# A change to a kernel

A Trainium2 kernel in Tile. Each change is traced through the code before it is run; then its result is given, and at the end why.

## The inputs

From the reference program:

~~~python
D_MODEL = 1024
BATCH = 1
SEQ = 512
DEPTH = 2
DEC_BATCH = 1
DEC_SEQ = 256
PAST_LEN = 128
N_MIXERS = 2
N_ATTN_LAYERS = (DEPTH + 1) // 2
N_CONV_LAYERS = DEPTH // 2
HEAD_DIM = 64
N_HEADS = D_MODEL // HEAD_DIM
N_KV_HEADS = N_HEADS // 4
Q_PER_KV = N_HEADS // N_KV_HEADS
WINDOW = 128
BLOCK = 128
N_BUCKETS = 32
MAX_DISTANCE = 128
CONV_WIDTH = 3
D_FF = 4 * D_MODEL
PLE_DIM = 256
EPS = 1e-6
NEG_INF = -1e30
kernel_name = "hybrid_swa_shortconv_encoder"
_drawn_inputs = setup_inputs
def setup_inputs(seed: int = 0) -> dict:
    key = jax.random.key(seed)
    ks = jax.random.split(key, 20)
    f32 = jnp.float32
    D = D_MODEL
    qkv_w = (N_HEADS + 2 * N_KV_HEADS) * HEAD_DIM
    def nrm(k, shape, scale):
        return jax.random.normal(k, shape, f32) * scale
    return {
        "x_prompt": nrm(ks[0], (BATCH, SEQ, D), 1.0),
        "x_sample": nrm(ks[1], (DEC_BATCH, DEC_SEQ, D), 1.0),
        "p_prompt": nrm(ks[2], (DEPTH, BATCH, SEQ, PLE_DIM), 1.0),
        "p_sample": nrm(ks[3], (DEPTH, DEC_BATCH, DEC_SEQ, PLE_DIM), 1.0),
        "rel_bias": nrm(ks[4], (N_BUCKETS, N_HEADS), 0.3),
        "attn_w_qkv": nrm(ks[5], (N_ATTN_LAYERS, D, qkv_w), D ** -0.5),
        "attn_w_o": nrm(ks[6], (N_ATTN_LAYERS, N_HEADS * HEAD_DIM, D), (N_HEADS * HEAD_DIM) ** -0.5),
        "attn_sink": nrm(ks[7], (N_ATTN_LAYERS, N_HEADS), 0.5),
        "conv_w_in": nrm(ks[8], (N_CONV_LAYERS, D, 3 * D), D ** -0.5),
        "conv_w": nrm(ks[9], (N_CONV_LAYERS, CONV_WIDTH, D), CONV_WIDTH ** -0.5),
        "conv_w_out": nrm(ks[10], (N_CONV_LAYERS, D, D), D ** -0.5),
        "mlp_w_up": nrm(ks[11], (DEPTH, D, D_FF), D ** -0.5),
        "mlp_w_down": nrm(ks[12], (DEPTH, D_FF, D), D_FF ** -0.5),
        "ple_w_gate": nrm(ks[13], (DEPTH, D, D), D ** -0.5),
        "ple_w_proj": nrm(ks[14], (DEPTH, PLE_DIM, D), PLE_DIM ** -0.5),
        "norm_mix": 1.0 + nrm(ks[15], (DEPTH, D), 0.05),
        "norm_mlp": 1.0 + nrm(ks[16], (DEPTH, D), 0.05),
        "norm_ple": 1.0 + nrm(ks[17], (DEPTH, D), 0.05),
        "final_norm": 1.0 + nrm(ks[18], (D,), 0.05),
    }
def setup_inputs(seed=0):
    import zlib
    import numpy as np
    out = dict(_drawn_inputs(seed))
    spreads = {}
    factors = {'attn_sink': 54.835, 'norm_ple': 6.243}
    for name, (base, spread) in spreads.items():
        noise = np.random.default_rng([zlib.crc32(name.encode()), seed]).standard_normal(out[name].shape)
        drawn = base * np.exp(spread * noise) if base else spread * noise
        out[name] = __import__('jax').numpy.asarray(drawn.astype(out[name].dtype))
    for name, factor in factors.items():
        out[name] = (out[name] * factor).astype(out[name].dtype)
    return out
~~~

## The kernel

This version passes the check below. Parts that the changes do not touch are left out, as marked.

~~~python
import itertools
from contextlib import ExitStack
import numpy as np
import concourse.bass as bass
import concourse.tile as tile
from concourse import mybir
from concourse._compat import with_exitstack
from concourse.masks import make_identity
F32 = mybir.dt.float32
F32R = mybir.dt.float32r
AF = mybir.ActivationFunctionType
ALU = mybir.AluOpType
PSUM = bass.MemoryType.PSUM
DRAM = bass.MemoryType.DRAM
P = 128
D = 1024
KB = D // P
SEQS = (512, 256)
T = sum(SEQS)
HEADS, KV, HD = 16, 4, 64
# ... lines 21 to 24 left out
CH = 1024
BM, BS, BO, BT, BL = 1, 3, 1, 2, 5
NA = 1
FG = 4
NG = FF // (FG * P)
H = T // 2
# ... lines 31 to 35 left out
def trunk_kernel(ctx: ExitStack, tc: tile.TileContext, a: dict, out: bass.AP):
# ... lines 37 to 40 left out
    slots = ctx.enter_context(tc.tile_pool(name="slots", bufs=1))
    wp = ctx.enter_context(tc.tile_pool(name="wp", bufs=2))
# ... lines 43 to 49 left out
    def tap(t, m):
        return vec[:, (7 + t) * KB + m : (7 + t) * KB + m + 1]
# ... lines 52 to 60 left out
    def split(hi, lo, src):
        first = act.activation(hi, src, AF.Copy)
        dve.tensor_tensor(lo, src, hi.bitcast(F32), ALU.subtract)
        return first.ins
    def fetch(src):
        raw = wp.tile([P, CH], F32, name="wraw", bufs=3)
        nc.sync.dma_start(raw[:, : src.shape[1]], src)
        return raw
    def weight(src, n, raw=None, tag="w"):
        m = CH if src is None else src.shape[1]
        if raw is None:
            raw = fetch(src)
        pool, bufs = (wp, 2) if tag == "w" else (more, 1)
        hi, lo = (pool.tile([P, CH], F32R, tag=f"{tag}{p}", name=f"{tag}{p}", bufs=bufs) for p in ("hi", "lo"))
        split(hi[:, :m], lo[:, :m], raw[:, :m])
        return blocks(hi[:, :m], n), blocks(lo[:, :m], n)
    BANKS = {"A": 4, "C": 2, "B": 2}
    def bank(tag, name):
        return psum.tile([P, 512], F32, tag=tag, name=name, bufs=BANKS[tag])
# ... lines 80 to 85 left out
    def both(name="mm", tag=None):
        return [t[:, :H] for t in fresh(name, 2, tag)]
    def pieces(ps):
        return [(t, H * i, H * i + H) for i, t in enumerate(ps)]
    def group2(ps, terms, first=True, last=True):
        n = len(terms)
        for i, (wh, wl, xh, xl) in enumerate(terms):
            for j, (w, x) in enumerate(((wh, xh), (wh, xl), (wl, xh))):
                for t, o, e in pieces(ps):
                    pe.matmul(t, lhsT=w, rhs=x[:, o:e], start=first and i == 0 and j == 0, stop=last and i == n - 1 and j == 2)
    def group(ps, terms, tokens=T):
# ... lines 97 to 108 left out
    more = None
    def slot(i, name, dt=F32R, n=T):
        return (slots if i < 32 else more).tile([P, n], dt, tag=f"S{i}", name=name)
    def big(name, dt=F32):
        nonlocal turn
        if more is None:
            return tmp.tile([P, T], dt, tag="t", name=name)
        turn += 1
        return tmp.tile([P, T], dt, tag=f"q{turn % 6}", name=name, bufs=1)
    def terms_of(w, xs, col=0):
        hi, lo = w
        c = slice(col, col + P)
        return [(wh[:, c], wl[:, c], xh, xl) for wh, wl, xh, xl in zip(hi, lo, *xs)]
# ... lines 122 to 124 left out
    class Norm:
        n = T
        def __init__(self, i, name, places, acc, rstd=None):
# ... lines 128 to 130 left out
        def block(self, m, xb):
            g = gain(self.i, m)
            hi, lo = (slot(self.places[8 * p + m], f"xs_{self.name}") for p in range(2))
            self.xs[0].append(hi[:])
            self.xs[1].append(lo[:])
            act.activation(hi[:], xb, AF.Copy, scale=g)
            dve.scalar_tensor_tensor(lo[:], xb, g, hi[:].bitcast(F32), ALU.mult, ALU.subtract)
            self.square(m, xb)
# ... lines 139 to 151 left out
        def acc_parts(self):
            ah, al = self.aside("ah", F32R), self.aside("al", F32R)
            self.last = split(ah, al, self.acc)
            return ah, al
        def table(self):
            if not self.ready:
                with tc.issue_after(self.last):
                    act.preload_act_table_set(EXP_LN)
            self.ready = True
        def sum_squares(self, psum, also=None, parts=None, tag=None):
            n = self.n
            ah, al = parts or self.acc_parts()
            terms = [(ones, ah), (ones, al)]
            if also is not None:
                sq = self.temp("sq")
                dve.tensor_tensor(sq, also, also, ALU.mult)
                terms.append((ones32, sq))
            if more is None:
                t = psum.tile([P, 1024], F32, tag="mm", name="ss")
                out = [(t[:, :512], 0, 512), (t[:, 512:n], 512, n)]
            else:
                out = pieces(both("ss", tag)) if n == T else [(fresh("ss")[:, :n], 0, n)]
            for t, o, e in out:
                for i, (w, z) in enumerate(terms):
                    pe.matmul(t, lhsT=w[:], rhs=z[:, o:e], start=i == 0, stop=i == len(terms) - 1)
            return out
        def rstd(self, psum, ss=None):
            for step in self.rstd_steps(psum, ss):
                step()
            return self.r
        def rstd_steps(self, psum, ss=None):
            n = self.n
            if ss is None:
                ss = self.sum_squares(psum)
# ... lines 186 to 198 left out
                    self.r = stat.tile([P, n], F32, tag="rstd", name=f"rstd_{self.name}")[:]
# ... lines 200 to 204 left out
    class Norm7(Norm):
        def __init__(self, i, name, places, aside, acc, rstd=None):
            super().__init__(i, name, places, acc, rstd)
            self.free, self.x12 = list(places), list(aside)
            self.xs = {k: {} for k in (*QS7.values(), "x12")}
        def place(self):
            return slot(self.free.pop(0), "xs7")
        def block(self, m, xb):
            g = gain(self.i, m)
            if m < KB // 2:
                for j, t in enumerate((self.place(), slot(self.x12.pop(0), "x12"))):
                    src = xb[:, j * H : j * H + H]
                    hi, lo = t[:, :H], t[:, H:]
                    act.activation(hi, src, AF.Copy, scale=g)
                    dve.scalar_tensor_tensor(lo, src, g, hi.bitcast(F32), ALU.mult, ALU.subtract)
                    self.xs[("x11", "x12")[j]][m] = hi, lo
            else:
                hi, lo = self.place(), self.place()
                act.activation(hi[:], xb, AF.Copy, scale=g)
                dve.scalar_tensor_tensor(lo[:], xb, g, hi[:].bitcast(F32), ALU.mult, ALU.subtract)
                for j, k in enumerate(("x21", "x22")):
                    self.xs[k][m - KB // 2] = hi[:, j * H : j * H + H], lo[:, j * H : j * H + H]
            self.square(m, xb)
        def combine(self, m):
            q1, q2 = big("q"), big("q")
            act.activation(q1[:], x(m), AF.Copy, scale=gain(self.i, m))
            act.activation(q2[:], x(m + KB // 2), AF.Copy, scale=gain(self.i, m + KB // 2))
            return Sums(q1, q2, [self.free.pop(0) for _ in range(4)], self.xs, m).steps()
    class Sums:
# ... lines 234 to 246 left out
        def high(self, i):
            t = [slot(self.places[2 * i + p], "t7") for p in range(2)]
            act.activation(t[0][:], (self.q1, self.q2)[i][:], AF.Copy)
            self.keep(t, (("t1", "t3"), ("t4", "t2"))[i])
            self.t = self.t + [t] if i else [t]
        def low(self, i):
            hi, lo = self.t[i]
            dve.tensor_tensor(lo[:], (self.q1, self.q2)[i][:], hi[:].bitcast(F32), ALU.subtract)
        def steps(self):
# ... lines 256 to 282 left out
    class Weights7:
        def __init__(self, src1, src2, plain=False):
# ... lines 285 to 289 left out
        def sums32(self):
            (r1, r2), a = self.raw, self.s[0]
            dve.tensor_tensor(a[:, :512], r1[:, :512], r2[:, :512], ALU.add)
            dve.tensor_tensor(a[:, 512:], a[:, :512], r2[:, 512:], ALU.add)
        def sums14(self):
            (r1, r2), (a, b) = self.raw, self.s
            dve.tensor_tensor(b[:, :512], r2[:, :512], r2[:, 512:], ALU.add)
            dve.tensor_tensor(b[:, 512:], r1[:, 512:], a[:, 512:], ALU.add)
        def high(self, group):
            self.due.add(group)
            names = self.GROUPS[group]
            if group in ("s32", "s14"):
                src = self.s[group == "s14"][:]
            else:
                src = self.raw[group != "direct"][:, CH - 512 * len(names) :]
            n = len(names) * 512
            if group == "s32" or (self.plain and group == "direct"):
                tag = "z"
            else:
                tag = "v" if group == "w22" else None
            if tag is None:
                hi, lo = (wp.tile([P, CH], F32R, name=f"w{p}", bufs=2) for p in ("hi", "lo"))
            else:
                hi, lo = (more.tile([P, n], F32R, tag=f"{tag}{p}", name=f"{tag}{p}", bufs=1) for p in ("hi", "lo"))
            act.activation(hi[:], src, AF.Copy)
            self.parts[group] = hi, lo, src
            for i, k in enumerate(names):
                c = slice(512 * i, 512 * i + 512)
                self.w[k] = hi[:, c], lo[:, c]
        def low(self, group):
            if group not in self.due:
                return
            self.due.remove(group)
            hi, lo, src = self.parts[group]
            dve.tensor_tensor(lo[:], src, hi[:].bitcast(F32), ALU.subtract)
        def split(self, group):
            self.high(group)
            self.low(group)
# ... lines 328 to 334 left out
    def product7(ps, w, key, xs, start, step=P, col=0):
        hi, lo = w.w[key]
        rhs = xs[QS7[key]]
        ks = [(slice(step * i + col, step * i + col + P), rhs[i]) for i in range(512 // step)]
        terms = [(hi[:, c], p) for c, ps_ in ks for p in ps_] + [(lo[:, c], ps_[0]) for c, ps_ in ks]
        for i, (a, b) in enumerate(terms):
            pe.matmul(ps, lhsT=a, rhs=b, start=start and i == 0, stop=i == len(terms) - 1, skip_group_check=True)
    pj = [dram.tile([KB, P, T], F32, name=f"pj{l}") for l in range(2)]
    def mixer_attention():
        s1, s2 = ExitStack(), ExitStack()
        psum = s2.enter_context(tc.tile_pool(name="psK", bufs=3, space=PSUM))
# ... lines 346 to 355 left out
        ET = mybir.EngineType
        order = {ET.Activation, ET.PE, ET.DVE, ET.SP}
        norm = Norm(0, "mix0", range(16, 32), 0)
        xs = norm.xs
# ... lines 360 to 372 left out
        def step(l, m, w, part, tag, vector):
            if tag == "L":
                t = ap.tile([P, T], F32, tag="L", name="pjs", bufs=BL)
            else:
                t = big("pjs")
            for ps, o, e in products(terms_of(w, part, col=m % 4 * P)):
                if vector:
                    dve.tensor_copy(t[:, o:e], ps)
                else:
                    act.activation(t[:, o:e], ps, AF.Copy)
            nc.sync.dma_start(pj[l][m], t[:])
        with tc.manual_schedule(engines=order):
            w0 = wp.tile([P, CH], F32, name="wraw", bufs=3)
# ... lines 386 to 404 left out
            hi = wp.tile([P, CH], F32R, name="whi", bufs=2)
# ... lines 406 to 422 left out
            bp = psum.tile([P, 512], F32, tag="S", name="bp", bufs=2)
# ... lines 424 to 428 left out
            ss = norm.sum_squares(psum)
        with s1:
# ... lines 431 to 485 left out
            def values(n):
# ... lines 487 to 493 left out
                src = ps[:, :256].rearrange("p (g d) -> p g d", g=KV)
# ... lines 495 to 502 left out
            psum = s1.enter_context(tc.tile_pool(name="psA", bufs=BM, space=PSUM))
# ... lines 504 to 507 left out
            def attend(g):
# ... lines 509 to 520 left out
                for s in SEQS:
                    hi_blk = lo_blk + s // P
                    for n in range(lo_blk, hi_blk):
# ... lines 524 to 529 left out
                        for hp in range(2):
                            L = ap.tile([P, 2, 384], F32, tag="L", name="L", bufs=BL)
                            for j in range(2):
                                h = REP * g + 2 * hp + j
                                S = psum.tile([P, 512], F32, tag="S", name="S", bufs=BS)
# ... lines 535 to 566 left out
                        O = psum.tile([P, 512], F32, tag="O", name="O", bufs=BO)
                        for b in range(nk):
# ... lines 569 to 578 left out
                            act.activation(ph[:], pt[:], AF.Copy)
# ... lines 580 to 583 left out
                        act.activation(ot[:], O[64:128, :], AF.Copy)
                        for j in range(2):
                            dst = heads[g][64 * j : 64 * j + 64, :, n * P : (n + 1) * P]
                            top = O[0:64, :].rearrange("p (c j q) -> p c j q", c=2, j=2)[:, :, j, :]
                            bot = ot[:].rearrange("p (c j q) -> p c j q", c=2, j=2)[:, :, j, :]
                            dve.tensor_tensor(dst, top, bot, ALU.add)
# ... lines 590 to 592 left out
            def split_heads(g):
                for i in range(2):
                    hi, lo = (slot(16 + 8 * p + 2 * g + i, "aos") for p in range(2))
                    split(hi[:], lo[:], heads[g][:, i, :])
                    aos[0].append(hi[:])
                    aos[1].append(lo[:])
            def output_part(m, w, col=0):
                for ps, o, e in products(terms_of(w, aos, col=col)):
                    dve.tensor_tensor(xa[m][:, o:e], xa[m][:, o:e], ps, ALU.add)
            def load_part(m0):
                for m in range(m0, m0 + 4):
                    xa[m] = slot(m, "xa", F32)
                    nc.sync.dma_start(xa[m][:], a["x"][m])
            def first_output():
                load_part(0)
                for j in range(2):
                    w = weight(a["w_o0"][j], 4)
                    for i in range(2):
                        output_part(2 * j + i, w, i * P)
            def second_output():
                split_heads(2)
                load_part(4)
                for m in range(4, KB):
                    output_part(m, weight(a["w_o1"][m - 4], 6))
            def keys1():
                keys(1, products(terms_of(weight(a["w_k"][1], KB), xs)))
            def projected():
                w = weight(a["proj"][1, 0], 2)
                for m in range(KB // 2):
                    step(1, m, w, part1, "t", False)
            part1 = [], []
            def inputs1():
                ps = [pair(2 + p, "p1", F32R) for p in range(2)]
                for k in range(2):
                    t = fetch(a["p"][1, :, k, :])
                    split(ps[0][:, k, :], ps[1][:, k, :], t[:, :T])
                    for p in range(2):
                        part1[p].append(ps[p][:, k, :])
            def begin_output():
                for g in range(2):
                    split_heads(g)
            beside = {
                (0, 5): (inputs1, keys1),
                (1, 5): (projected,),
                (2, 5): (begin_output, first_output),
            }
            for g in range(KV - 1):
                for n in range(2):
                    beside[g, 2 + 2 * n] = (lambda c=2 * g + 2 + n: queries(c),)
            for g in range(KV):
                attend(g)
            second_output()
            split_heads(3)
        return xa, aos
    xa, aos = mixer_attention()
    psum = ctx.enter_context(tc.tile_pool(name="ps", bufs=8, space=PSUM))
    more = ctx.enter_context(tc.tile_pool(name="more", bufs=1))
    tmp = ctx.enter_context(tc.tile_pool(name="tmpB", bufs=1))
    pairs = [main.tile([P, 2, T], F32, tag=f"x{j}", name="x") for j in range(KB // 2)]
    def x(m, o=0, n=T):
        return pairs[m // 2][:, m % 2, o : o + n]
    def add(m, ps, src=None):
        src = x(m) if src is None else src
# ... lines 656 to 665 stand in the diff
    def up_chunk(l, u):
        f = 4 * (u // 2) + u % 2
        return Weights7(a["up"][l, f], a["up"][l, f + 2], plain=u < PLAIN[l])
    PLAIN = 2, 2
    def weave(*chains):
        for steps in itertools.zip_longest(*chains):
            for step in steps:
                if step:
                    step()
    def first_chunk(l, norm, early):
        w = []
        def behind(i):
            if i == 4:
                w.append(up_chunk(l, 0))
            if i == 6:
                w[0].split("direct")
            if i == 7:
                w[0].split("second")
            if i % 2 and i // 2 < early:
                weave(norm.combine(i // 2))
        return w, behind
    ET = mybir.EngineType
    def second_inputs(places):
        part = [], []
        ws = []
        def behind(i):
            if i < 2:
                raw = fetch(a["p"][1, :, i, :])
                hi, lo = (slot(places[2 * i + p], "p1") for p in range(2))
                split(hi[:], lo[:], raw[:, :T])
                part[0].append(hi[:])
                part[1].append(lo[:])
            elif i == 3:
                ws.append(weight(a["proj"][1, 1], 2))
            elif i == 5:
                ws.append(up_chunk(0, 0))
            elif i == 7:
                ws[1].split("second")
        def product(m):
            ps = both("pj", "ABCA"[m])
            group2(ps, terms_of(ws[0], part, col=m * P))
            return ps
        return behind, product, ws
    def ahead(norm, product, w, places):
        ps = []
        def copied(m):
            t = slot(places[m], "pjs", F32)
            for f, o, e in pieces(ps[m]):
                act.activation(t[:, o:e], f, AF.Copy)
            nc.sync.dma_start(pj[1][KB // 2 + m], t[:])
        w.split("direct")
        for m in range(KB // 2):
            ps.append(product(m))
            if m > 0:
                copied(m - 1)
        parts = norm.acc_parts()
        norm.table()
        weave(norm.combine(0))
        copied(m)
        weave(norm.combine(1))
        return parts
    def mlp(l, norm, nxt, w, places, early, product=None):
        xs = norm.xs
        r = parts = None
        todo = list(range(early, KB // 2))
        groups = [{k: {} for k in QS7.values()} for _ in range(NG)]
        pend = []
        def rectified(t, src, o, e, op):
            dve.scalar_tensor_tensor(t[:, o:e], src, 0.0, r[:, o:e], op, ALU.mult)
        def squared(t):
            act.activation(t[:], t[:], AF.Square)
        def acts_of(u, y1, y2, rest):
            own = places[7 * (u % 2) : 7 * (u % 2) + 7]
# ... lines 739 to 755 left out
        def late(n=1):
            for _ in range(n):
                if pend:
                    pend.pop(0)()
        def up_plain(u, w, make, then):
# ... lines 761 to 770 left out
            for n, (i, ks, sides) in enumerate(order):
# ... lines 772 to 784 left out
                if n == 0:
                    v = make()
                    if not known and not parts:
                        parts = norm.acc_parts()
# ... lines 789 to 794 left out
                    if product and not known:
                        ss = norm.sum_squares(psum, parts=parts, tag="C")
                elif n == 1:
                    if not product and not known:
                        ss = norm.sum_squares(psum, parts=parts, tag="C")
                    if v.plain and not soon:
                        v.split("direct")
                    steps = [] if known else norm.rstd_steps(psum, ss)
# ... lines 803 to 820 left out
        def up(u, w, make, then):
            first = u == PLAIN[l]
# ... lines 823 to 827 left out
            seven = isinstance(v, Weights7)
# ... lines 829 to 871 left out
        def down(g, h, w, make, then):
            xg = groups[g]
            top, low = ([x(4 * h + 2 * i + s) for s in range(2)] for i in range(2))
# ... lines 875 to 887 left out
            if h == 0:
                late()
            v = make()
            a = [bank("A", "a")[:, :H] for _ in range(2)]
            products(a, "w11", True)
            c = copies("C", a)
            w.split("w22")
            v.sums32()
            b = [bank("B", "b")[:, :H] for _ in range(2)]
            products(b, "s3", True)
            p = big("p")
            for i in range(2):
                act.activation(p[:, i * H : i * H + H], b[i], AF.Copy)
            products(a, "s2", False)
            d = copies("B", a)
            for i in range(2):
                t = low[i].rearrange("p (a n) -> p a n", a=2)
                q = p[:, None, i * H : i * H + H].broadcast_to([P, 2, H])
                dve.tensor_tensor(t, t, q, ALU.subtract)
            v.sums14()
            v.high("s32")
            products(c, "w12", False)
            added(top, 0, c, ALU.add)
            v.high("direct")
            products(a, "s1", False)
            added(low, H, a, ALU.subtract)
            v.low("direct")
            products(d, "w22", False)
            added(low, 0, d, ALU.subtract)
            products(a, "s4", False)
            added(top, H, a, ALU.add)
            return v
        def last_down(chunks, then):
            late(9)
            src = [groups[NG - 1]["whole"][k] for k in ((0, 0), (1, 0), (0, 1), (1, 1))]
            for j in range(KB // 2):
                if j + 1 < KB // 2:
                    chunks.append(then(j + 1))
                ps = [both(), both()]
                ts = [terms_of(chunks[j], [[t[p] for t in src] for p in range(2)], col=i * P) for i in range(2)]
                for i, part in ((0, 0), (1, 0), (0, 1), (1, 1)) if j == 0 else ((0, None), (1, None)):
                    if part is None:
                        group2(ps[i], ts[i])
                    else:
                        group2(ps[i], (ts[i][::2], ts[i][:0:-2])[part], part == 0, part == 1)
                    if part != 0:
                        m = 2 * j + i
                        add(m, ps[i])
                        nxt.block(m, x(m))
        ups = [(up if u >= PLAIN[l] else up_plain, u) for u in range(2 * NG)]
        jobs = ups[:2]
        for g in range(NG - 1):
            jobs += [ups[2 * g + 2], (down, g, 0), (down, g, 1), ups[2 * g + 3]]
        with tc.manual_schedule(engines={ET.Activation, ET.PE, ET.DVE}):
            if product:
                parts = ahead(norm, product, w, places[5:7] + places[12:])
                todo = todo[2:]
            for i, (job, *args) in enumerate(jobs):
                def make():
                    if i + 1 == len(jobs):
                        return None
                    what, *n = jobs[i + 1]
                    if what is not down:
                        return up_chunk(l, *n)
                    k = (KB // 2) * n[0] + 2 * n[1]
                    return Weights7(a_down[k], a_down[k + 1])
                a_down = a["down"][l]
                w = job(*args, w, make, lambda j: weight(a["down"][l, (NG - 1) * (KB // 2) + j], FG))
            last_down(w, lambda j: weight(a["down"][l, (NG - 1) * (KB // 2) + j], FG))
    def gate(w, xs, o, n):
        ts = terms_of(w, [[t[:, o : o + n] for t in p] for p in xs])
        if n == T:
            gp = both("gate")
            group2(gp, ts)
            return pieces(gp)
        gp = fresh("gate")
# ... lines 964 to 970 stand in the diff
            dve.tensor_tensor(t[:, i:e], ps, r[:, o + i : o + e], ALU.mult)
        nxt.gated = act.activation(t[:, :n], t[:, :n], AF.Sigmoid).ins
        dve.tensor_tensor(t[:, :n], pr[:, :n], t[:, :n], ALU.mult)
# ... lines 974 to 985 stand in the diff
        for m in range(KB):
            if m < 2:
                w = weight(a["gate"][1, m], KB)
            else:
                raw, i = fetch(a["gate"][1, m]), m - 2
                most = [slot(full[6 * p + i], "gw")[:] for p in range(2)]
                less = [rest[p][i // 3][:, i % 3 * (CH - T) : (i % 3 + 1) * (CH - T)] for p in range(2)]
                split(*most, raw[:, :T])
                split(*less, raw[:, T:])
                w = tuple(blocks(most[p], T // P) + blocks(less[p], (CH - T) // P) for p in range(2))
            ws.append(w)
        s0, s1 = SEQS
        first, second = Last(0, s0, *finals[0]), Last(s0, s1, *finals[1])
        def product(fin, m):
            return gate(ws[m], norm.xs, fin.o, fin.n)
        def block(fin, m, gp=None):
            return gated(1, m, gp or product(fin, m), r, fin.o, fin.n, fin, prs)
        gps = [product(first, m) for m in range(2)]
        r = norm.rstd(psum)
        for m in range(KB):
            first.square(m, block(first, m, gps[m] if m < 2 else None))
        groups = ((0, 3), (3, 3), (6, 2))
        held = [slot(i, "y", F32)[:, : n * s1].rearrange("p (m n) -> p m n", m=n) for i, (_, n) in zip(ys, groups)]
        y = {m + i: t[:, i, :] for t, (m, n) in zip(held, groups) for i in range(n)}
        outs = [more.tile([P, CH], F32, tag=tag, name="o", bufs=1) for tag in ("sum0", "sum1", "zhi", "zlo")]
        left = list(range(KB))
        adds = []
        def gate_of(m):
            [(ps, _, _)] = product(second, m)
            pr = slot(prs[m % 3], "pr", F32)
            nc.sync.dma_start(pr[:, :s1], pj[1][m, :, s0:])
            t = big("gt")
            dve.tensor_tensor(t[:, :s1], ps, r[:, s0:], ALU.mult)
            second.gated = act.activation(t[:, :s1], t[:, :s1], AF.Sigmoid).ins
            return t, pr
        def added(m, t, pr):
            dve.tensor_tensor(t[:, :s1], pr[:, :s1], t[:, :s1], ALU.mult)
            dve.tensor_tensor(x(m, s0, s1), x(m, s0, s1), t[:, :s1], ALU.add)
        def squared(m):
            if m == 0:
                return act.activation(second.acc, x(m, s0, s1), AF.Square)
            sq = second.temp("sq")
            act.activation(sq, x(m, s0, s1), AF.Square)
            adds.append(lambda: dve.tensor_tensor(second.acc, second.acc, sq, ALU.add))
        def stored(n):
            for _ in range(n):
                i = left.pop(0)
                o = outs[i // 2][:, i % 2 * s0 : i % 2 * s0 + s0]
                dve.scalar_tensor_tensor(o, x(i, 0, s0), gain(6, i), rf, ALU.mult, ALU.mult)
                nc.sync.dma_start(out[i, :, :s0], o)
        ET = mybir.EngineType
        with tc.manual_schedule(engines={ET.Activation, ET.PE, ET.DVE}):
            parts = first.acc_parts()
            for m in range(KB):
                t, pr = gate_of(m)
                if m == 0:
                    ss = first.sum_squares(psum, parts=parts)
                while adds:
                    adds.pop(0)()
                if 2 <= m < 5:
                    stored(2 if m < 4 else 1)
                added(m, t, pr)
                if m == 0:
                    steps = first.rstd_steps(psum, ss)
                    steps.pop(0)()
                if m < KB - 1:
                    squared(m)
                    act.activation(y[m], x(m, s0, s1), AF.Copy, scale=gain(6, m))
                for step in steps:
                    step()
                steps = []
                rf = first.r
                if m == 5:
                    stored(1)
                if m == KB - 2:
                    adds.pop(0)()
                    parts = second.acc_parts()
            second.last = second.gated
            second.table()
            ss = second.sum_squares(psum, also=x(m, s0, s1), parts=parts)
            dve.tensor_scalar(y[m], x(m, s0, s1), gain(6, m), None, ALU.mult)
            stored(1)
            logs, newton, result = second.rstd_steps(psum, ss)
            logs()
            stored(1)
            newton()
            result()
            rf = second.r
# ... lines 1074 to 1128 stand in the diff
    w2 = weight(a["w_o2"], 2, tag="z")
    for i, m in enumerate(PAIRED):
        if i == 1:
            w += [weight(a["w_o0"][3], 4)] * 2
        ps = both()
        if m < KB // 2:
            group2(ps, terms_of(w[m], [p[4:] for p in aos], col=m % 2 * P))
        else:
            group2(ps, terms_of(w2, [p[6:] for p in aos], col=(m - 4) * P))
        add(m, ps, xa[m])
        n1.block(m, x(m))
# ... lines 1140 to 1150 stand in the diff
        n5,
        full=xs1[17:] + act1[:1],
        rest=act1[1:5],
        prs=act1[5:8],
        ys=act1[8:11],
        finals=((act1[11], act1[12]), (act1[13], xs1[16])),
    )
def _t5_onehot():
    steps = np.array([1, 2, 3, 4, 5, 6, 7, 8, 12, 16, 23, 32, 46, 64, 91])
    rel = np.arange(512) - 255
    n = np.abs(rel)
    bucket = np.where(rel > 0, 16, 0) + (n[:, None] >= steps[None, :]).sum(1)
    inside = n <= 128
    onehot = np.zeros((32, 512), np.float32)
    onehot[bucket[inside], np.nonzero(inside)[0]] = 1.0
    mask = np.where(inside, 0.0, NEG).astype(np.float32)[None, :]
    return onehot, mask
def _layout(i):
    c = np.ascontiguousarray
    f = {k: np.asarray(v) for k, v in i.items()}
    def cols(w):
        k, m = w.shape
        return c(w.reshape(k // P, P, m // P, P).transpose(2, 1, 0, 3).reshape(m // P, P, k))
    def rows(w, n, step):
        k, m = w.shape
        g = k // (n * P)
        return c(
            w.reshape(g, n, P, m // step, step).transpose(0, 3, 2, 1, 4).reshape(g * (m // step), P, n * step)
        )
    qkv, wo = f["attn_w_qkv"][0], f["attn_w_o"][0]
    x = np.concatenate([f["x_prompt"][0].T, f["x_sample"][0].T], 1)
# ... lines 1182 to 1187 left out
    return {
# ... lines 1189 to 1198 left out
        "w_o0": rows(wo[:, :512], 4, 256),
        "w_o1": cols(wo[:768, 512:]),
        "w_o2": rows(wo[768:, 512:], 2, 512)[0],
        "w_in": cols(f["conv_w_in"][0]),
        "w_out": cols(f["conv_w_out"][0]),
        "up": c(np.stack([cols(w) for w in f["mlp_w_up"]])),
# ... lines 1205 to 1208 left out
def kernel(**inputs):
# ... lines 1210 to 1213 left out
    for name, v in _layout(inputs).items():
        arrays[f"in_{name}"] = v
        args[name] = nc.dram_tensor(f"in_{name}", v.shape, mybir.dt.from_np(v.dtype), kind="ExternalInput").ap()
    out = nc.dram_tensor("out", (KB, P, T), F32, kind="ExternalOutput").ap()
# ... lines 1218 to 1221 left out
    s0 = SEQS[0]
    return np.ascontiguousarray(y[:, :s0].T)[None], np.ascontiguousarray(y[:, s0:].T)[None]
~~~

## The check

Each version is built for the chip and then run in the instruction-level simulator with its race detector on. The run must end, and the outputs must be finite and agree with the reference within bounds. A version can fail by a data race, a semaphore race, a deadlock, NaN or inf, wrong values, a read of memory that it has not written, or a refusal by the build. The simulator fills memory that was never written with NaN and refuses most reads of bytes that still belong to an earlier tile. Tile gives a tile its slot at its first write; tiles of one tag take their slots in the order in which the code first writes them, while other ready work may be reordered; a deadlock over slots is found when the kernel is built.

## Change 1, to the kernel above

~~~diff
--- before.py
+++ after.py
@@ -656,10 +656,11 @@
         for t, o, e in pieces(ps):
             dve.tensor_tensor(x(m)[:, o:e], src[:, o:e], t, ALU.add)
     PAIRED = [m + i for m in range(KB // 2) for i in (0, KB // 2)]
-    def project_add(w, src, norm, behind):
+    def project_add(w, src, norm, behind, first):
         for i, m in enumerate(PAIRED):
             ps = both()
-            group2(ps, terms_of(weight(w[m], KB), src))
+            ts = terms_of(first if i == 0 else weight(w[m], KB), src)
+            group2(ps, [ts[k] for k in (*PAIRED[:6], *PAIRED[:5:-1])])
             add(m, ps)
             norm.block(m, x(m))
             behind(i)
@@ -964,7 +965,7 @@
         group(gp, ts, n)
         return [(gp[:, :n], 0, n)]
     def gated(l, m, gp, r, o, n, nxt, places):
-        pr = slot(places[m % 3], "pr", F32)
+        pr = places(m) if callable(places) else slot(places[m % 3], "pr", F32)
         nc.sync.dma_start(pr[:, :n], pj[l][m, :, o : o + n])
         t = big("gt")
         for ps, i, e in gp:
@@ -974,12 +975,15 @@
         xb = x(m, o, n)
         dve.tensor_tensor(xb, xb, t[:, :n], ALU.add)
         return xb
-    def ple(norm, nxt, places):
+    def ple(norm, nxt, behind):
+        def place(m):
+            return more.tile([P, CH], F32, tag=("sum0", "sum1", "zhi")[PAIRED.index(m) % 3], name="pr", bufs=1)
         r = None
-        for m in range(KB):
+        for i, m in enumerate(PAIRED):
             gp = gate(weight(a["gate"][0, m], KB), norm.xs, 0, T)
             r = norm.rstd(psum) if r is None else r
-            nxt.block(m, gated(0, m, gp, r, 0, T, nxt, places))
+            nxt.block(m, gated(0, m, gp, r, 0, T, nxt, place))
+            behind(i)
     def last_ple(norm, full, rest, prs, ys, finals):
         rest = [[slot(rest[2 * p + i], "gwr") for i in range(2)] for p in range(2)]
         ws = []
@@ -1074,55 +1078,211 @@
             for yb, (m, n) in zip(held, groups):
                 dve.tensor_tensor(yb, yb, rf[:, None, :].broadcast_to([P, n, s1]), ALU.mult)
                 nc.sync.dma_start(out[m : m + n, :, s0:].rearrange("m p t -> p m t"), yb)
-    def mixer_conv(norm, nxt, places, held, behind):
-        ys = [], []
-        r = None
+    def conv_weights(kind, p, plain=False):
+        f = (KB, 2 * KB, 0)[kind] + p
+        return Weights7(a["w_in"][f], a["w_in"][f + KB // 2], plain)
+    def conv_head(norm):
+        w = []
+        def behind(i):
+            if i in (1, 3):
+                weave(norm.combine(i // 2))
+            if i == 4:
+                w.append(conv_weights(0, 0, True))
+            if i == 6:
+                w[0].split("direct")
+            if i == 7:
+                w[0].split("second")
+        return w, behind
+    def mixer_conv(norm, w, held, finals, places, outs):
+        xs = norm.xs
+        s0, s1 = SEQS
         Z = T + 3
-        for m in range(KB):
-            cp = both("c")
-            group2(cp, terms_of(weight(a["w_in"][KB + m], KB), norm.xs))
-            up = both("u")
-            group2(up, terms_of(weight(a["w_in"][2 * KB + m], KB), norm.xs))
-            if r is None:
-                r = norm.rstd(psum)
-                r2 = slot(held[4], "rstd2", F32)
-                act.activation(r2[:], r, AF.Square)
-            c = big("c")
-            for t, o, e in pieces(cp):
-                dve.tensor_tensor(c[:, o:e], t, r2[:, o:e], ALU.mult)
-            z = slot(held[m % 2], "z", F32, Z)
-            y = slot(held[2 + m % 2], "y", F32, Z)
-            s0, s1 = SEQS
+        z, y = ([slot(held[2 * j + i], "zy"[j], F32, Z) for i in range(2)] for j in range(2))
+        r2 = slot(held[4], "rstd2", F32)
+        for i in range(2):
             for o in (0, s0 + 1, T + 2):
-                nc.gpsimd.memset(z[:, o : o + 1], 0.0)
-            for o, e in ((0, H), (H, s0), (s0, T)):
-                k, i = 1 + (o >= s0), o // H
-                dve.tensor_tensor(z[:, o + k : e + k], c[:, o:e], up[i][:, o - i * H : e - i * H], ALU.mult)
-            n = T + 1
-            dve.tensor_scalar(y[:, :n], z[:, 0:n], tap(0, m), None, ALU.mult)
-            dve.scalar_tensor_tensor(y[:, :n], z[:, 1 : 1 + n], tap(1, m), y[:, :n], ALU.mult, ALU.add)
-            dve.scalar_tensor_tensor(y[:, :n], z[:, 2 : 2 + n], tap(2, m), y[:, :n], ALU.mult, ALU.add)
-            bp = both("b")
-            group2(bp, terms_of(weight(a["w_in"][m], KB), norm.xs))
-            b = big("b")
-            for t, o, e in pieces(bp):
-                dve.tensor_tensor(b[:, o:e], t, r[:, o:e], ALU.mult)
-            dve.tensor_tensor(b[:, :s0], b[:, :s0], y[:, :s0], ALU.mult)
-            dve.tensor_tensor(b[:, s0:], b[:, s0:], y[:, s0 + 1 : n], ALU.mult)
-            hi, lo = (slot(places[8 * p + m], "ys") for p in range(2))
-            split(hi[:], lo[:], b[:])
-            ys[0].append(hi[:])
-            ys[1].append(lo[:])
-        project_add(a["w_out"], ys, nxt, behind)
+                nc.gpsimd.memset(z[i][:, o : o + 1], 0.0)
+        jobs = [(kind, p) for p in range(KB // 2) for kind in range(3)]
+        pend, kept, done = [], {}, {}
+        ys = [None] * KB, [None] * KB
+        parts_of = iter(places)
+        def late(n=1):
+            for _ in range(n):
+                if pend:
+                    pend.pop(0)()
+        def split_out(m):
+            hi, lo = (slot(next(parts_of), "ys") for _ in range(2))
+            split(hi[:], lo[:], done.pop(m)[:])
+            ys[0][m], ys[1][m] = hi[:], lo[:]
+        def taps(i, p):
+            m, n = p + i * (KB // 2), T + 1
+            yr = []
+            def second(t):
+                dve.scalar_tensor_tensor(y[i][:, :n], z[i][:, t : t + n], tap(t, m), y[i][:, :n], ALU.mult, ALU.add)
+            def times():
+                yr.append(big("yr"))
+                kept["yr", i] = yr[0]
+                dve.tensor_tensor(yr[0][:, :s0], y[i][:, :s0], r[:, :s0], ALU.mult)
+            return [
+                lambda: act.activation(y[i][:, :n], z[i][:, 0:n], AF.Copy, scale=tap(0, m)),
+                lambda: second(1),
+                lambda: second(2),
+                times,
+                lambda: dve.tensor_tensor(yr[0][:, s0:], y[i][:, s0 + 1 : n], r[:, s0:], ALU.mult),
+            ]
+        def zpart(i, src, o, e, at=0):
+            k = 1 + (o >= s0)
+            dve.tensor_tensor(z[i][:, o + k : e + k], kept["c", i][:, o:e], src[:, o - at : e - at], ALU.mult)
+        def top(kind, p, ps, o):
+            if kind == 0:
+                if o == 0:
+                    kept["c", 0] = big("c1")
+                dve.tensor_tensor(kept["c", 0][:, o : o + H], ps, r2[:, o : o + H], ALU.mult)
+            elif kind == 1:
+                for f, e in ((0, H),) if o == 0 else ((H, s0), (s0, T)):
+                    zpart(0, ps, f, e, o)
+                if o:
+                    pend.extend(taps(0, p))
+            else:
+                if o == 0:
+                    t = big("b1") if p == KB // 2 - 1 else slot(finals.pop(0), "b", F32)
+                    done[p] = t
+                t = done[p]
+                dve.tensor_tensor(t[:, o : o + H], ps, kept["yr", 0][:, o : o + H], ALU.mult)
+        def low(kind, p, ps, q, o):
+            if o:
+                kept["low"] = big("low")
+            t = kept["low"]
+            dve.tensor_tensor(t[:, o : o + H], ps, q, ALU.add)
+            if o:
+                return
+            if kind == 0:
+                kept["c", 1] = t
+                dve.tensor_tensor(t[:], t[:], r2[:], ALU.mult)
+            elif kind == 1:
+                zpart(1, t, 0, s0)
+                zpart(1, t, s0, T)
+                pend.extend(taps(1, p))
+            else:
+                f = big("b2") if p == KB // 2 - 1 else slot(finals.pop(0), "b", F32)
+                dve.scalar_tensor_tensor(f[:], t[:], -1.0, kept["yr", 1][:], ALU.mult, ALU.mult)
+                done[p + KB // 2] = f
+        def plain(w, v):
+            ps = [both(f"c{i + 1}", "BC"[i]) for i in range(2)]
+            for n, (i, ks) in enumerate([(i, ks) for i in range(2) for ks in ((0, 6), (6, 8))]):
+                for k in range(*ks):
+                    m, h = PAIRED[k] % (KB // 2), PAIRED[k] // (KB // 2)
+                    c = slice(P * m, P * m + P)
+                    hi, lo = w.w[f"w{i + 1}{h + 1}"]
+                    for j, (wt, part) in enumerate(((hi, 0), (hi, 1), (lo, 0))):
+                        for o in range(2):
+                            pe.matmul(
+                                ps[i][o],
+                                lhsT=wt[:, c],
+                                rhs=xs[f"x{h + 1}{1 + o}"][m][part],
+                                start=k == 0 and j == 0,
+                                stop=k == KB - 1 and j == 2,
+                            )
+                if n == 0:
+                    parts = norm.acc_parts()
+                    norm.table()
+                    weave(norm.combine(2))
+                elif n == 1:
+                    ss = norm.sum_squares(psum, parts=parts, tag="A")
+                    steps = norm.rstd_steps(psum, ss)
+                    steps[0]()
+                    weave(norm.combine(3), [v.sums32, v.sums14, lambda: v.split("direct")])
+                    for step in steps[1:]:
+                        step()
+                    act.activation(r2[:], norm.r, AF.Square)
+                elif n == 2:
+                    v.split("s32")
+                    kept["c", 0], kept["c", 1] = big("c1"), big("c2")
+                    for o in range(2):
+                        c = slice(H * o, H * o + H)
+                        dve.tensor_tensor(kept["c", 0][:, c], ps[0][o], r2[:, c], ALU.mult)
+                else:
+                    for o in range(2):
+                        c = slice(H * o, H * o + H)
+                        dve.scalar_tensor_tensor(kept["c", 1][:, c], ps[1][o], -1.0, r2[:, c], ALU.mult, ALU.mult)
+            return norm.r
+        a_out = a["w_out"]
+        def seven(kind, p, w, make, first, last):
+            w.low("s32")
+            w.split("s14")
+            late()
+            v = make()
+            a = bank("A", "a")[:, :H]
+            product7(a, w, "w11", xs, True)
+            late()
+            c = bank("A" if first else "C", "c")[:, :H]
+            act.activation(c, a, AF.Copy)
+            late()
+            w.split("w22")
+            late()
+            b = bank("A" if first else "B", "b")[:, :H]
+            product7(b, w, "s3", xs, True)
+            q = big("p")[:, :H]
+            act.activation(q, b, AF.Copy)
+            late(2)
+            if v:
+                v.sums32()
+            product7(a, w, "s2", xs, False)
+            d = bank("B", "d")[:, :H]
+            act.activation(d, a, AF.Copy)
+            late(2)
+            if v:
+                v.sums14()
+                v.high("s32")
+            late(len(pend))
+            product7(c, w, "w12", xs, False)
+            if v:
+                v.high("direct")
+            top(kind, p, c, 0)
+            product7(a, w, "s1", xs, False)
+            low(kind, p, a, q, H)
+            if v:
+                v.low("direct")
+            if last:
+                v = weight(a_out[PAIRED[0]], KB)
+                for m in list(done):
+                    if m != p:
+                        split_out(m)
+            product7(d, w, "w22", xs, False)
+            low(kind, p, d, q, 0)
+            product7(a, w, "s4", xs, False)
+            top(kind, p, a, H)
+            return v
+        ET = mybir.EngineType
+        with tc.manual_schedule(engines={ET.Activation, ET.PE, ET.DVE}):
+            for i, (kind, p) in enumerate(jobs):
+                def make():
+                    return conv_weights(*jobs[i + 1]) if i + 1 < len(jobs) else None
+                if i == 0:
+                    v = make()
+                    r = plain(w, v)
+                else:
+                    v = seven(kind, p, w, make, i == 1, i + 1 == len(jobs))
+                w = v
+            split_out(KB - 1)
+            split_out(KB // 2 - 1)
+        project_add(a["w_out"], ys, *outs, first=w)
     class Last(Norm):
         def __init__(self, o, n, acc, rstd):
             self.o, self.n = o, n
             super().__init__(6, f"final{o}", (), acc, rstd)
     xs0 = [*range(32, 42), *range(8, 15), *range(7), *range(16, 20)]
     act0 = [7, *range(20, 24), 28, 29, *range(24, 28), 15, 30, 31]
-    held = xs0[17:] + act0 + [xs0[16]]
-    xs1 = held[:20] + xs0[:8]
-    act1 = xs0[8:15] + held[20:] + [xs0[15]]
+    rest = xs0[17:] + act0
+    old = xs0[:16]
+    xs3, aside3 = rest[:20] + old[:8], rest[20:24]
+    held = old[8:13]
+    finals = old[13:] + rest[20:23]
+    parts = [rest[23], xs0[16], rest[24], finals[0], finals[1], xs3[0], xs3[7], finals[2]]
+    parts += [xs3[14], finals[3], xs3[17], finals[4], xs3[3], xs3[4], xs3[10], xs3[11]]
+    others = [i for i in rest + old if i not in parts]
+    xs1 = others[:20] + parts[:8]
+    act1 = parts[8:15] + others[20:] + parts[15:]
     n1 = Norm7(2, "mlp0", xs0, act0[7:11], act0[11])
     behind, product, w0 = second_inputs(xs0[24:])
     w = [weight(a["w_o0"][2], 4)] * 2
@@ -1140,11 +1300,12 @@
         behind(i)
     n2 = Norm(4, "ple0", xs0[:16], xs0[16])
     mlp(0, n1, n2, w0[1], act0, 0, product)
-    n3 = Norm(1, "mix1", xs0[17:] + act0[:5], act0[5])
-    ple(n2, n3, act0[6:9])
+    n3 = Norm7(1, "mix1", xs3, aside3, rest[24])
+    wc, behind = conv_head(n3)
+    ple(n2, n3, behind)
     n4 = Norm7(3, "mlp1", xs1, act1[7:11], act1[11])
     w1, behind = first_chunk(1, n4, 2)
-    mixer_conv(n3, n4, xs0[:16], act0[9:14], behind)
+    mixer_conv(n3, wc[0], held, finals[:], parts, (n4, behind))
     n5 = Norm(5, "ple1", xs1[:16], xs1[16])
     mlp(1, n4, n5, w1[0], act1, 2)
     last_ple(
~~~

### Trace

1. Hunks in order.
- `project_add` gains `first` and a K order `(*PAIRED[:6], *PAIRED[:5:-1])`.
- `gated` takes a callable for `pr`. `ple` walks `PAIRED`, puts `pr` in `more` tags sum0/sum1/zhi, and calls `behind(i)`.
- `conv_weights` and `conv_head` are new. `mixer_conv` is rewritten: one plain job, eleven seven-product jobs, banks A/B/C, `big` tags q0..q5, delayed taps.
- Slot lists: `rest`, `old`, `xs3`, `aside3`, `held`, `finals`, `parts`, `others`, `xs1`, `act1`. `n3` becomes `Norm7`.

2. K order. PAIRED is 0,4,1,5,2,6,3,7, so `PAIRED[:5:-1]` is 7,3. The eight terms each occur once, and `group2` counts start and stop by position. The call `project_add(a["w_out"], ys, *outs, first=w)` passes n4, behind and the last job's `weight(a_out[PAIRED[0]], KB)`, which is what `i == 0` needs.

3. `pr` tags in `ple`. Trips 0..7 use sum0, sum1, zhi, sum0, sum1, zhi, sum0, sum1. At i=6 `split("direct")` of a plain chunk takes zhi/zlo. The last `pr` in zhi was i=5, so no later `pr` in that tag waits behind the long-lived weights. The sums of the next chunk write sum0/sum1 in `plain`, after trips 6 and 7 have read theirs. Each tile is [P, CH], and the reads cover only the columns the DMA wrote.

4. Slot lists in numbers. `rest` = 0-6, 16-19, 7, 20-23, 28, 29, 24-27, 15, 30, 31 (25 entries). `old` = 32-41, 8-13. `xs3` = `rest[:20]` + 32-39; `aside3` = 26, 27, 15, 30; acc = 31. `held` = 40, 41, 8, 9, 10; `finals` = 11, 12, 13, 26, 27, 15. In `ple` the blocks of n3 take 4·1 + 4·2 = 12 places and combines 0 and 1 take 8, exactly `rest[:20]`. Combines 2 and 3 take 32-39 in `plain`, after the gates that read n2 there.

5. Are slots 26, 27, 15 overwritten while x12 is still an operand? `finals.pop(0)` gives 26 at kind 2, p=1, long before the last job. `self.xs = {k: {} for k in (*QS7.values(), "x12")}` adds "x12" beside the values of QS7, and `product7` reads only `xs[QS7[key]]`. The mapping is left out; the separate addition indicates that x12 is not among those values. Only `plain` reads x12 by name, and it is over by then.

6. `parts` is 30, 14, 31, 11, 12, 0, 16, 13, 22, 26, 29, 27, 3, 4, 19, 7: sixteen distinct slots. At the last job `done` holds 0,4,1,5,2,6,3, and all but 3 are split.
- m=0 reads 11 and writes 30, 14; m=4 reads 12 and writes 31, 11; m=1 reads 13 and writes 12, 0; m=5 reads 26 and writes 16, 13; m=2 reads 27 and writes 22, 26; m=6 reads 15 and writes 29, 27.
- Every reused source was read by an earlier split. Slots 0, 16, 22, 29 are `xs3[0]`, `[7]`, `[14]`, `[17]`, the x11 tiles, whose last product w11 is already issued. Splits 7 and 3 come after every product and use t1/t3 tiles.

7. Next lists. `others` has 41 − 15 = 26 entries, since 14 is outside `rest + old`. So `xs1` has 28 and `act1` 7 + 6 + 1 = 14. The first twenty of xs1 are free of ys, so n4 can be written while `project_add` reads ys; `xs1[20:]` are ys slots and wait for mlp 1.

8. Plain job. `ks` (0,6), (6,8) run for each i; start at k=0, j=0 and stop at k=7, j=2, each in its own bank (B for c1, C for c2). The reads of w11/w12 end at n=1, and `v.split("s32")` reuses the z tag at n=2. `v.split("direct")` takes the second whi beside w's "second" group. `sum_squares` uses A, and `norm.r` is assigned before `r2` reads it.

9. Accumulation onto ACT-written PSUM. `act.activation(c, a, AF.Copy)` is followed by `product7(c, w, "w12", xs, False)`. The Trainium skill (PSUM) says ACT writes do not touch has_written, so the bits must be set over 384 columns. In trip 1, c is an A bank. `ahead` and later matmuls wrote A banks at width H, and `both` always cuts to `:H`. The d bank (B) and later c banks (C) were matmul-written by `plain` at H. The bits stay set.

10. Banks in trip 1: a, c, b in A, while the two `ss` banks are released after the rstd steps; d takes a B bank whose c1 was read at n=2. Afterwards b and d share B's two banks, c uses C and a uses A. No tag asks for more than it has.

11. Algebra against `down`: c after w12 gives top/0, a after s1 gives −low/H, d after w22 gives −low/0, a after s4 gives top/H, with q belonging to both low halves. `low` forms ps + q, the negative. Kind 0 keeps −c, kind 1 multiplies two negatives, kind 2 applies −1.0. `plain` also stores −c2. The signs agree.

12. Taps. Zeros sit at columns 0, 513, 770; tokens land at 1..512 and 514..769. Output token t ≥ 512 has index t+1, matching `y[i][:, s0 + 1 : n]` with n=769. Kind 1 leaves ten steps in `pend`; the next job runs 1+1+1+1+2+2 and then `late(len(pend))`, before `top` reads `kept["yr", 0]`. z and y are not rewritten until the next kind 1.

13. `big` rotation. For p=3, kind 2 makes yr1, p, yr0, b1, low, b2: six consecutive distinct tags. c1 survives c2, p, low, three allocations. The temporaries of Norm are in left-out lines; those cannot be counted.

14. Weights. At `make()` two raws are wanted; w's first raw was released by the previous job's `low("direct")`, and w's second by `split("w22")`, which precedes `v.sums32`. `v.high("s32")` follows s3 and s2, `v.high("direct")` follows w11 and w12. In the last job `weight(a_out…)` takes the direct group's slot while s14 lives on. No cycle appears in the ordered queues.

15. Operands. Each DVE instruction has one PSUM input (`top`, `low`, `zpart`, the c2 scale). GpSimd memsets touch SBUF only. Widened tags move from 26, 27, 15, 30 to 40, 41, 8, 9, four for four, so space does not grow.

16. Weighing. No fault was found. The riskiest new access is the rewriting of slots 26, 27, 15 while n3 is still in use, closed by `product7` reading `xs[QS7[key]]` with "x12" kept apart. Residual risk lies in the unseen Norm temporaries and the manual order. The forecast is a pass.

Verdict before the run: it passes the check (chance of passing: 83 in 100).

### Result

The version passed the check. It also gave the right result on a Trainium2 chip.

## Why change 1 passed

A near version deadlocked:

~~~text
DeadlockException: Deadlock detected!
Tile whi_10393 (needed by I-10395, InstActivation from kernel.py::314) is waiting for a slot of tag 'whi' (without tag= or offset=, a tile's tag is its name) of pool 'wp' (bufs=2); all of that tag's slots are held by whi_10338, whi_10388.
Tile wraw_10755 (needed by I-10756, InstDMACopy from kernel.py::67) is waiting for a slot of tag 'wraw' (without tag= or offset=, a tile's tag is its name) of pool 'wp' (bufs=3); all of that tag's slots are held by wraw_10262, wraw_10607, wraw_10688.
If the tiles on a line above must be live at the same time, raise bufs= for their tag or give some of them another tag.
[cut]
~~~

From that version to this one:

~~~diff
--- before.py
+++ after.py
@@ -1207,8 +1207,10 @@
                         dve.scalar_tensor_tensor(kept["c", 1][:, c], ps[1][o], -1.0, r2[:, c], ALU.mult, ALU.mult)
             return norm.r
-        def seven(kind, p, w, v, first, last):
+        a_out = a["w_out"]
+        def seven(kind, p, w, make, first, last):
             w.low("s32")
             w.split("s14")
             late()
+            v = make()
             a = bank("A", "a")[:, :H]
             product7(a, w, "w11", xs, True)
@@ -1243,4 +1245,5 @@
                 v.low("direct")
             if last:
+                v = weight(a_out[PAIRED[0]], KB)
                 for m in list(done):
                     if m != p:
@@ -1250,18 +1253,19 @@
             product7(a, w, "s4", xs, False)
             top(kind, p, a, H)
+            return v
         ET = mybir.EngineType
         with tc.manual_schedule(engines={ET.Activation, ET.PE, ET.DVE}):
             for i, (kind, p) in enumerate(jobs):
-                v = conv_weights(*jobs[i + 1]) if i + 1 < len(jobs) else None
+                def make():
+                    return conv_weights(*jobs[i + 1]) if i + 1 < len(jobs) else None
                 if i == 0:
+                    v = make()
                     r = plain(w, v)
                 else:
-                    if v is None:
-                        wo = weight(a["w_out"][PAIRED[0]], KB)
-                    seven(kind, p, w, v, i == 1, v is None)
+                    v = seven(kind, p, w, make, i == 1, i + 1 == len(jobs))
                 w = v
             split_out(KB - 1)
             split_out(KB // 2 - 1)
-        project_add(a["w_out"], ys, *outs, first=wo)
+        project_add(a["w_out"], ys, *outs, first=w)
     class Last(Norm):
         def __init__(self, o, n, acc, rstd):
~~~

The tight place is tag `whi` of pool `wp`, `bufs=2`. In a non-plain chunk, `high` sends s32 to `z` and w22 to `v`, so direct and s14 take `whi`. Each job enters `seven` with direct in one slot, and `w.split("s14")` takes the other.

The near version called `weight(a["w_out"][PAIRED[0]], KB)` before `seven` in the last job. Its `whi` took the second slot. The s14 activation then needed a third, but direct could be released only after products w11 and w12, and w12 accumulates onto `c`, whose copy `act.activation(c, a, AF.Copy)` follows that activation on ACT in the order fixed by `manual_schedule`. The w_out weights are read only in `project_add`, later still. The message fits: `whi_10393`, needed by an InstActivation, waits while `whi_10338` and `whi_10388` hold both slots. These are likely s14, direct and w_out in turn. The waiting `wraw_10755` is likely a later prefetch stuck behind this.

Here `v = weight(a_out[PAIRED[0]], KB)` stands under `if last:`, after w12 and s1, so direct's slot comes free while s14 stays for s4. Moving `make()` behind `w.split("s14")` only shifts raw loads; no run isolates that move. The deciding rule, from the code and the message: a tile takes its slot at first write and, when all of its tag's slots are held, needs an earlier holder's last access, here its last reader, to be orderable before it.

The trace in hindsight. The forecast was right. Step 14 decided it: it places the w_out weights in the direct group's slot "while s14 lives on". It did not count what an earlier `weight` call would do, and step 16 ranked slots 26, 27 and 15 as riskier than this.

Steps 5 and 6 rested on the left-out `QS7` mapping, step 13 left Norm's temporaries uncounted, and step 14 relied on the left-out `GROUPS`. The pass settles that slots and ordering held for this build, and the chip run gave the right result.

To carry over. When a weight prefetch moves across a job in a manually ordered schedule, count the live tiles of its tag at its first write and at the next split of that tag. Where they fill its slots, confirm that one holder's last access is orderable before that write.
